# Transformer block with two FFNs, two attention branches and gated output

A Trainium2 kernel in Tile, and a series of changes to it. Each change is traced through the code, then its result is given.

Most fp32 matmul operands are split into an F32R high part and a remainder, and TensorE sums the products of the parts in PSUM banks drawn by tag. The FFN and gate projections use a seven-product block scheme: `up_order` lists products (n, m), `prep` splits the weight block four steps ahead, and `begin(s)` builds the activation combinations at fixed steps. SBUF tiles share tags with the slot counts in `BUFS`, and PSUM banks share the counts in `PSUM`, where "av" has one. Attention runs 16 heads in four steps each: `scores` makes two rows, and `apply`, two steps later, transposes the weights and multiplies by the values, with late work queued in lists. Order comes from data dependencies, from slots, and from `order` and `pe`, which chain instructions as written; the FFN stands in `with tc.manual_schedule():`.

## The inputs

The reference program's inputs, by name, type and shape:

~~~text
x: float32 [1, 1024, 1024]
p: float32 [1, 1, 1024, 256]
ffn1_norm: float32 [1, 1024]
ffn1_w_gate: float32 [1, 1024, 2816]
ffn1_w_up: float32 [1, 1024, 2816]
ffn1_w_down: float32 [1, 2816, 1024]
mix_norm: float32 [1, 1024]
w_in: float32 [1, 1024, 5128]
forget_bias: float32 [1, 8]
q_norm: float32 [1, 64]
k_norm: float32 [1, 64]
w_branch_fox: float32 [1, 512, 1024]
w_branch_sb: float32 [1, 512, 1024]
w_out: float32 [1, 1024, 1024]
ffn2_norm: float32 [1, 1024]
ffn2_w_gate: float32 [1, 1024, 2816]
ffn2_w_up: float32 [1, 1024, 2816]
ffn2_w_down: float32 [1, 2816, 1024]
ple_norm: float32 [1, 1024]
w_ple_gate: float32 [1, 1024, 1024]
w_ple_proj: float32 [1, 256, 1024]
~~~

## The kernel

This version passes the check below. Parts that the changes do not touch are left out, as marked.

~~~python
from contextlib import ExitStack
from itertools import chain as seq, islice
import types
import concourse.bass as bass
import concourse.tile as tile
from concourse import mybir
from concourse._compat import with_exitstack
from concourse.masks import make_identity
F32 = mybir.dt.float32
F32R = mybir.dt.float32r
BF16 = mybir.dt.bfloat16
AF = mybir.ActivationFunctionType
ALU = mybir.AluOpType
AX = mybir.AxisListType
NOSYNC = mybir.DependencyInfo(mybir.DependencyClass.NoSync, mybir.DependencyReason.DATA)
P = 128
S = 1024
D = 1024
FF = 2816
KD = D // P
NT = S // P
NF = FF // 256
HD = 64
NH = 8
EPS = 1e-6
BIG = 1e30
PSUM = {"sc": 3, "pt": 2, "av": 1, "pf": 2}
BUFS = {"X": 2, "H": 4, "RAW": 2, "WH": 3, "WL": 3, "T": 6, "GF": 2, "RN": 2,
        "Q": 2, "KH": 2, "KL": 2, "Y": 2, "PT": 4}
FQ, FK, FV, FL, SQ, SK, SV, GFOX, GSB = 0, 512, 1024, 1536, 1544, 2056, 2568, 3080, 4104
# ... lines 31 to 37 left out
):
    nc = tc.nc
    cp = ctx.enter_context(tc.tile_pool(name="const", bufs=1))
    st = ctx.enter_context(tc.tile_pool(name="stats", bufs=4))
    sb = ctx.enter_context(tc.tile_pool(name="sb", bufs=2))
    pp = ctx.enter_context(tc.tile_pool(name="pp", bufs=2, space=bass.MemoryType.PSUM))
    dp = ctx.enter_context(tc.tile_pool(name="dram", bufs=1, space=bass.MemoryType.DRAM))
    uid = [0]
    def nm(s):
        uid[0] += 1
        return f"{s}_{uid[0]}"
    def slot(tag, shape, dt=F32):
        pad = -shape[-1] % 16
        t = sb.tile([*shape[:-1], shape[-1] + pad], dt, tag=tag, bufs=BUFS[tag], name=nm(tag))
        return t[:, :, :shape[-1]] if pad else t
    def stat(shape, tag, bufs=4):
        return st.tile(shape, F32, tag=tag, bufs=bufs, name=nm(tag))
    ring = [0, 0, 0]
    def bank(tag):
        return pp.tile([P, 512], F32, tag=tag, bufs=PSUM[tag], name=nm("ps"))
    def ps1():
        ring[0] += 1
        return bank(("pt", "pf", "pt", "pf")[ring[0] % 4])
    def ps2():
        ring[1] += 1
        return bank(("sc", "sc", "sc", "av")[ring[1] % 4])
    last = {}
    manual = [False]
    def pe(ins):
        order("pe", ins)
    def order(key, ins):
        prev = last.get(key)
        if prev is not None and not manual[0]:
            tc.add_manual_dep(ins.ins, prev.ins.name, NOSYNC, reason="order")
        last[key] = ins
    def f(ap):
        return ap.bitcast(F32)
    def run(steps):
        for _ in steps:
            pass
    def weave(steps, side):
# ... lines 79 to 83 left out
        assert not side
    def split(hi, lo, src, eng_hi, eng_lo, ordered=False):
        a = nc.scalar.copy(hi, src) if eng_hi is nc.scalar else eng_hi.tensor_copy(hi, src)
        b = eng_lo.tensor_sub(lo, src, f(hi))
        if ordered:
            order("act" if eng_hi is nc.scalar else "dve", a)
            order("dve", b)
    def wload(pieces, nk, n, tags=("WH", "WL"), eng_lo=nc.gpsimd):
        return wsplit(wraw_load(pieces, nk, n), nk, n, tags, eng_lo)
    def wraw_load(pieces, nk, n, tag="RAW"):
# ... lines 94 to 99 left out
        return raw
    def wsplit(raw, nk, n, tags=("WH", "WL"), eng_lo=nc.gpsimd):
        hi = whigh(raw, nk, n, tags[0])
        return hi, wlow(raw, hi, nk, n, tags[1], eng_lo)
    def whigh(raw, nk, n, tag):
        hi = slot(tag, [P, nk, n], F32R)
        order("wh", nc.scalar.copy(hi[:], raw[:]))
        return hi
    def wlow(raw, hi, nk, n, tag, eng_lo=nc.gpsimd):
        lo = slot(tag, [P, nk, n], F32R)
        if nk == 1:
# ... lines 111 to 118 left out
    def kp(w):
        return w.rearrange("(k p) n -> p k n", p=P)
    identf = cp.tile([P, P], F32, name="identf")
    make_identity(nc, identf[:])
    mask_fox = cp.tile([P, P], F32, name="mask_fox")
    nc.gpsimd.memset(mask_fox[:], 0.0)
    nc.gpsimd.affine_select(mask_fox[:], mask_fox[:], [[-1, P]], ALU.is_ge, -BIG, base=0, channel_multiplier=1)
    mask_sb = cp.tile([P, P], F32, name="mask_sb")
    nc.gpsimd.memset(mask_sb[:], 0.0)
    nc.gpsimd.affine_select(mask_sb[:], mask_sb[:], [[-1, P]], ALU.is_ge, 1.0, base=-1, channel_multiplier=1)
    mhalf = cp.tile([P, 16], F32, name="mhalf")
    nc.vector.memset(mhalf[:], -0.5)
    ones1 = cp.tile([P, 1], F32, name="ones1")
    nc.vector.memset(ones1[:], 1.0)
    gains = cp.tile([P, 3, KD], F32, name="gains")
    xd = dp.tile([KD, P, S], F32, name="x_mid")
    pd = dp.tile([KD, P, S], F32, name="p_proj")
    yd = dp.tile([8, 2, P, S], F32, name="y_pairs")
    gd = dp.tile([16, P, S], F32, name="gates")
    fd = dp.tile([NH, S], F32, name="forget_sums")
    ad = [dp.tile([NF, P, 7, 512], F32, name=f"hidden_{i}") for i in range(2)]
    def scratch():
        return {"t": [slot("PT", [P, 2, 512]) for _ in range(2)], "n": 0}
    def norm_begin(X, i, half, q, tags=("Q", "Q", "KH", "KH")):
        return {"x": X, "g": gains[:, i, :], "half": half, "q": q, "tags": tags, "w": {}}
    def norm_sq(N, k, eng=nc.gpsimd):
# ... lines 145 to 178 left out
    def norm_mul(N, k):
        nc.vector.scalar_tensor_tensor(norm_at(N, k), N["x"][:, k, :], N["g"][:, k:k + 1], N["row"][:], ALU.mult, ALU.mult)
# ... lines 181 to 184 left out
    def norm_low(N, k, eng=nc.vector):
        B = N["B"][k // 4]
        eng.tensor_sub(B[:, 1, k % 4, :], N["x"][:, k, :], f(B[:, 0, k % 4, :]))
    def rows_begin(X, gB):
        return {"rows": True, "x": X, "g": gB, "h": {}, "r": {}}
    def spread(gB):
        ones = slot("T", [1, P])
        nc.vector.memset(ones[:], 1.0)
        banks = [bank("sc") for _ in range(2)]
        for i, ps in enumerate(banks):
            pe(nc.tensor.matmul(ps[:], ones[:], gB[0:1, i * 512:i * 512 + 512], start=True, stop=True))
        for i, ps in enumerate(banks):
            nc.vector.tensor_copy(gB[:, i * 512:i * 512 + 512], ps[:])
    zero = []
    def busy(n):
        if not zero:
            zero.append(slot("T", [P, 512], BF16))
            nc.vector.memset(zero[0][:], 0.0)
            return
        ps = bank("av")
        for _ in range(n):
            pe(nc.tensor.matmul(ps[:], zero[0][:, 0:P], zero[0][:], start=True, stop=True))
    def rows_stat(N, t, tag, first=False):
        xt = N["x"][:, t, :]
        h = N["h"][t] = slot(tag, [P, D])
        ss = stat([P, 1], "ss")
        rs = N["r"][t] = stat([P, 1], "rt", 8)
        nc.scalar.activation(h[:], xt, AF.Square, scale=D ** -0.5, accum_out=ss[:])
        if first:
            nc.scalar.activation(ss[:], ss[:], AF.Copy, bias=EPS)
        else:
            nc.gpsimd.tensor_scalar(ss[:], ss[:], EPS, None, ALU.add)
        nc.gpsimd.tensor_tensor(rs[:], ss[:], mhalf[:, 0:1], ALU.pow)
    def rows_mul(N, t):
        nc.vector.scalar_tensor_tensor(N["h"][t][:], N["x"][:, t, :], N["r"].pop(t)[:], N["g"][:], ALU.mult, ALU.mult)
# ... lines 220 to 224 left out
    def rows_high(N, t, new_bank):
        cs = slice(t * P, (t + 1) * P)
        N["v"] = N.get("v", {})
        N["v"][t] = [turn(N["h"][t], b, new_bank()) for b in range(2)]
        for b in range(2):
            nc.scalar.copy(N["B"][b][:, 0, :, cs], N["v"][t][b])
    def rows_low(N, t):
        cs = slice(t * P, (t + 1) * P)
        for b, v in enumerate(N["v"].pop(t)):
            nc.vector.tensor_sub(N["B"][b][:, 1, :, cs], v, f(N["B"][b][:, 0, :, cs]))
    def claim(t):
        nc.vector.memset(t[:, 0, 0:1], 0.0)
    def finished(X, dst, half, k):
        if k % 2:
            nc.sync.dma_start(dst[k - 1:k + 1, :, half * 512:half * 512 + 512].rearrange("k p n -> p k n"), X[half][:, k - 1:k + 1, :])
    def load_res(X, src, half, b):
        nc.sync.dma_start(X[half][:, 4 * b:4 * b + 4, :], src[4 * b:4 * b + 4, :, half * 512:half * 512 + 512].rearrange("k p n -> p k n"))
# ... lines 242 to 334 left out
    HOMES = {"12": ("T",) * 4, 3: "H", 5: "X", 6: "H", 7: ("T",) * 4, 4: "X"}
    UP_TAGS = {"raw": {0: ("GF", "RN"), 1: ("WH", "WH"), 2: ("RAW", "RAW"), 3: ("WH", "WH"), 4: ("KH", "KL")}, "sum": {1: "WH", 2: "KL", 3: "KL"}, "hl": ("WL", "WL", "WL", "KL") + ("PT",) * 4 + ("WL", "WL", "WL", "PT"), "B": HOMES}
    PR = ((0, 0, (0, 0)), (1, 1, (0, 0)), (4, 2, (0, 1)), (3, 3, (1, 1)), (6, 4, (0, 1)), (5, 5, (1, 1)), (2, 6, (1, 0)))
# ... lines 338 to 346 left out
    def make_down(wdown, hid, chunks, scale, sum_tags):
        D_ = {}
        OP = {}
        A_ = {}
        groups = [None, None]
        def pairs(c):
            j0, j1 = chunks[c]
            return [(j, min(j + 2, j1)) for j in range(j0, j1, 2)]
# ... lines 355 to 361 left out
        def wd_sub(o, a, b):
            for x_, y_, z_ in zip(o, a, b):
                nc.vector.tensor_sub(x_, y_, z_)
        def wd_sums(c, m):
            if m == 1:
                D_[c, "t1"] = [slot(sum_tags[0], [P, 2, 512])[:, 0:j1 - j0, :] for j0, j1 in pairs(c)]
                wd_sub(D_[c, "t1"], D_[c, 0, 1], D_[c, 0, 0])
            elif m == 2:
                D_[c, "t2"] = [slot(sum_tags[1], [P, 2, 512])[:, 0:j1 - j0, :] for j0, j1 in pairs(c)]
                wd_sub(D_[c, "t2"], D_[c, 1, 1], D_[c, "t1"])
            elif m == 3:
                wd_sub(D_[c, 0, 1], D_[c, 1, 1], D_[c, 0, 1])
            else:
                wd_sub(D_[c, 1, 0], D_[c, 1, 0], D_[c, "t2"])
        def load_hid(c, i, held=None):
            raw = A_[c, i] = []
            tags = (("GF", "RN"), ("KH", "KL"), ("Q", "Q"))[(7 * c + i) % 3]
# ... lines 379 to 393 left out
        def prep(c, i):
            wt = D_[c, *((0, 0), (1, 0), ("t2",), ("t1",), (1, 1), (0, 1), (1, 0))[i]]
            for which, src in ((1, wt), (0, A_.pop((c, i), ()))):
                k = 0
                for s in src:
                    k = operand(c, i, which, k, s)
            if c + 1 < len(chunks):
                if i == 3:
                    wd_block(c + 1, 0, 0, ("WH", "WH"))
                    wd_block(c + 1, 1, 0, (("RAW", "RAW"), ("WL", "WL"))[(c + 1) % 2])
                elif i == 5:
                    wd_block(c + 1, 0, 1, ("T", "T"))
                    wd_block(c + 1, 1, 1, ("T", "T"))
        def product(c, i, X):
            g = 0 if i in (0, 2, 5, 6) else 1
            fresh = i in (0, 1, 3)
            if fresh:
                groups[g] = [bank(t) for t in (("sc", "sc", "sc", "av"), ("pt", "pf", "pt", "pf"))[g]]
            act, wt = OP.pop((c, i))
            nk = chunks[c][1] - chunks[c][0]
            half, d = PR[i][2]
            def matmuls(t):
                n = 0
                for a, b in ((0, 0), (0, 1), (1, 0)):
                    for k in range(nk):
                        pe(nc.tensor.matmul(groups[g][t][:], wt[:, b, k, t * P:(t + 1) * P], act[:, a, k, :], start=(fresh and n == 0), stop=(i in (6, 1, 4) and n == 3 * nk - 1), skip_group_check=True))
                        n += 1
            def evict(t):
                xs = X[half][:, d * 4 + t, :]
                if scale == 1.0:
                    nc.vector.tensor_add(xs, groups[g][t][:], xs)
                else:
                    nc.vector.scalar_tensor_tensor(xs, groups[g][t][:], scale, xs, ALU.mult, ALU.add)
            return matmuls, evict
        def sums(c, i):
            if c and i < 2 or i in (3, 4):
                wd_sums(c, (1, 2, None, 3, 4)[i])
        return types.SimpleNamespace(sums=sums, wd_block=wd_block, wd_sums=wd_sums, load_hid=load_hid, operand=operand, prep=prep, product=product, chunks=chunks)
    def up_order(nm_, rows=False):
        seqn = [(2, 1), (1, 5), (2, 2), (1, 6), (2, 6), (1, 7), (2, 5), (1, 3), (2, 7), (1, 4)]
        if rows:
            seqn.insert(-1, (3, 1))
        for n in range(3, nm_ - 1):
            seqn += [(n, 1)][rows and n == 3:] + [(n - 1, 4), (n, 2), (n - 1, 3), (n, 6), (n, 5), (n, 7)]
        n = nm_ - 1
        return seqn + [(n, 1), (n - 1, 4), (n, 2), (n, 6), (n, 5), (n, 7), (n - 1, 3), (n, 3), (n, 4)]
    def make_up(N, src, nm_, tags, first_fn, first_done=None, over=None):
        B = {}
        W, hls, E = {}, {}, {}
        turns = {"hl": 0}
        def load(n):
            W[n] = {"r": [slot(t, [P, 4, 256]) for t in tags["raw"].get(n, (("WH", "WH"), ("KH", "KL"))[n % 2])]}
            for kh in range(2):
                nc.sync.dma_start(W[n]["r"][kh][:], src(n)[:, 4 * kh:4 * kh + 4, :])
        def part(n, m):
            r = W[n]["r"]
            one, two = slice(0, P), slice(P, 256)
            if m == 6 or m == 5 and "s" in W[n]:
                return W[n]["s"][:, m - 5]
            return {1: r[0][:, :, one], 5: r[0][:, :, two], 7: r[0][:, :, two], 2: r[1][:, :, one], 3: r[1][:, :, one], 4: r[1][:, :, two]}[m]
        def plain(f_, half, parts=(0, 1), out=True):
            if parts[0] == 0:
                bank_of["plain", f_] = bank(("pt", "pf")[f_])
            ps = bank_of["plain", f_]
            i = 12 * parts[0]
# ... lines 459 to 466 left out
        def silu(f_, half):
# ... lines 468 to 470 left out
            if first_done is not None and half:
                first_done(0, f_, E[0][f_])
        def sums(n, eng=nc.gpsimd, split_=False):
            a21 = part(n, 5)
            W[n]["s"] = slot(tags["sum"].get(n, "RAW"), [P, 2, 4, P])
# ... lines 476 to 479 left out
        def third_sum(n, eng):
            eng.tensor_sub(part(n, 7), part(n, 1), part(n, 7))
        def last_sum(n, eng=nc.gpsimd):
            eng.tensor_sub(part(n, 2), part(n, 2), part(n, 6))
        def prep(n, m, eng=nc.vector):
            if m == (2 if n == 3 else 1) and n > 2:
                sums(n, nc.vector if n == 3 else nc.gpsimd)
            k = turns["hl"]
            turns["hl"] += 1
            tag = tags["hl"][k] if k < len(tags["hl"]) else tags.get("cycle", ("WL", "WL", "WL", "Q", "Q", "PT"))[k % 6]
            hl = hls[n, m] = slot(tag, [P, 2, 4, P], F32R)
            split(hl[:, 0], hl[:, 1], part(n, m), nc.scalar, eng)
            if m == 2 and n > 2:
                last_sum(n)
            if m == 3:
                if n + 2 < nm_:
                    load(n + 2)
                elif over is not None:
                    over(n + 2 - nm_)
        bank_of = {}
        def product(n, m, cols=slice(0, 512)):
            key = (n, {1: "b", 6: "b", 7: "b", 4: "b", 2: "a", 5: "d", 3: "d"}[m])
            if m in (1, 2, 5):
# ... lines 503 to 519 left out
        def right(t, b, k):
            if isinstance(t, list):
                return t[2 * b + k // 2][:, k % 2, :]
            return t[:, b, k, :]
        def rows():
            return "rows" in N[0]
        def cut(t, a, j):
            return t[:, a, :, j * P:(j + 1) * P] if rows() else t[:, a, j:j + 1, :]
# ... lines 528 to 534 left out
        def high(m, j, src):
            for ks, hi in pieces(m, 0, j):
                nc.scalar.copy(hi, src[:, ks] if len(src.shape) == 3 and src.shape[1] > 1 else src)
        def low(m, j, src, eng=nc.vector):
            for (ks, hi), (_, lo) in zip(pieces(m, 0, j), pieces(m, 1, j)):
                eng.tensor_sub(lo, src[:, ks] if src.shape[1] > 1 else src, f(hi))
        C = {}
# ... lines 542 to 546 left out
        def h0(j, i):
            return N[0]["x"][:, 4 * i + j:4 * i + j + 1, :]
# ... lines 549 to 584 left out
        def combo_l(j):
            low(5, j, diff(j))
# ... lines 587 to 600 left out
        def combo_d(j):
            if rows():
                nc.vector.tensor_sub(w(j, 0), f(cut(B[2], 0, j)), w(j, 1))
                nc.vector.tensor_add(w(j, 0), w(j, 0), f(cut(B[2], 1, j)))
            else:
                nc.vector.tensor_sub(w(j, 0), h0(j, 1), w(j, 1))
        def combo_e(j):
            if j == 0:
                B[4] = home(4)
            high(4, j, w(j, 0))
            low(4, j, w(j, 0))
        def begin(s):
            if s == 0:
                sums(2, nc.vector, True)
            elif s == 1:
                for q in range(4):
                    combo_s(q, 7)
            elif s == 2:
                last_sum(1, nc.vector)
            elif s == 3:
                third_sum(2, nc.vector)
            elif s == (8 if rows() else 7):
                last_sum(2, nc.vector)
            d_at, e_at = ((3, 4, 5, 6), (6, 7, 8, 9)) if rows() else ((2, 2, 5, 5), (5, 6, 7, 8))
            for j in range(4):
                if s == d_at[j]:
                    combo_d(j)
            for j in range(4):
                if s == e_at[j]:
                    combo_e(j)
        return types.SimpleNamespace(a=combo_a, b=combo_b, t=combo_t, l=combo_l, u=combo_u, s=combo_s, load=load, prep=prep, sums=sums, last_sum=last_sum, plain=plain, silu=silu, product=product, begin=begin, E=E, B=B, bank_of=bank_of)
    def ffn(N, wg, wu, wd, resid, hid, tags, entry, tail):
        wsrc = [kp(w[0]) for w in (wg, wu)]
        wdown = wd[0].rearrange("(j k p) n -> k p j n", k=2, p=P)
        LA = 4
        nm_ = 2 * NF
        seqn = up_order(nm_, "w" in tags)
        U = make_up(N, lambda n: wsrc[n % 2][:, :, n // 2 * 256:n // 2 * 256 + 256], nm_, tags, AF.Silu)
        E = U.E
        def evict(n, m, ps):
            up, j = n % 2, n // 2
            if m == 1:
                E[n] = [slot(t, [P, 2, 512]) for t in tags.get("E", {}).get(n, (("GF", "RN"), ("Y", "Y"))[up])]
            e1, e2 = E[n]
            if m == 1:
                nc.scalar.copy(e1[:, 0, :], ps[:])
            elif m == 6:
                nc.scalar.copy(e1[:, 1, :], ps[:])
            elif m == 7:
                nc.scalar.copy(e2[:, 1, :], ps[:])
                nc.vector.tensor_add(e2[:, 1, :], e2[:, 1, :], U.bank_of[n, "d"][:])
            elif m == 2:
                nc.vector.tensor_add(e1[:, 0, :], e1[:, 0, :], ps[:])
            elif m == 3:
                nc.vector.tensor_add(e1[:, 1, :], e1[:, 1, :], ps[:])
            if not up:
                if m == 7:
                    nc.scalar.activation(e2[:, 1, :], e2[:, 1, :], AF.Silu)
                elif m == 4:
                    nc.scalar.activation(e2[:, 0, :], ps[:], AF.Silu)
                elif m == 3:
                    nc.scalar.activation(e1[:], e1[:], AF.Silu)
                return
            g1, g2 = E[n - 1]
            if m == 7:
                nc.vector.tensor_mul(g2[:, 1, :], g2[:, 1, :], e2[:, 1, :])
            elif m == 4:
                nc.vector.tensor_mul(g2[:, 0, :], g2[:, 0, :], ps[:])
                nc.sync.dma_start(hid[j, :, 1:3, :], g2[:])
            elif m == 3:
                nc.vector.tensor_mul(g1[:], g1[:], e1[:])
                nc.sync.dma_start(hid[j, :, 0, :], g1[:, 0, :])
# ... lines 673 to 678 left out
        with tc.manual_schedule():
# ... lines 680 to 700 left out
            X = [slot("X", [P, KD, 512]) for _ in range(2)][::-1]
# ... lines 702 to 736 left out
        manual[0] = False
    def wload_nat(w, cols, tags=(("WH", "WL"), ("WH", "WL")), eng_lo=nc.gpsimd):
        n = sum(b - a for a, b in cols)
        return [wload([kp(w)[:, 4 * kh:4 * kh + 4, a:b] for a, b in cols], 4, n, tags[kh], eng_lo) for kh in range(2)]
    ALT = (("T", "GF"), ("T", "RN"))
    win = w_in[0]
    hT = []
    lfs = cp.tile([P, NT, NH], F32, name="log_f")
    NAT = (("WH", "WL"), ("WH", "WL"))
    def mix_nat(cols, tags):
        n = sum(b - a for a, b in cols)
        return [wload([kp(win)[:, 4 * kh:4 * kh + 4, a:b] for a, b in cols], 4, n, tags[kh]) for kh in range(2)]
# ... lines 749 to 763 left out
    def add_load(cell, fn):
        cell["i"] = len(loads)
        loads.append([cell, fn])
# ... lines 767 to 772 left out
    def fill_bank():
        return bank("pf")
    def wide_bank():
        ring[2] += 1
        return bank(("pf", "sc", "av", "sc", "pf", "sc")[ring[2] % 6])
# ... lines 778 to 792 left out
    def fox_qk_units(pair, cell, tags=NAT, sq_tag="PT", new_bank=fill_bank):
        add_load(cell, lambda: mix_nat([(FQ + pair * P, FQ + pair * P + P), (FK + pair * P, FK + pair * P + P)], tags))
        def unit(t):
# ... lines 796 to 802 left out
            N = cell["n"][half]
# ... lines 804 to 815 left out
    def new_stacks():
        return slot("Q", [P, S], F32R), slot("KH", [P, S], F32R), slot("KL", [P, S], F32R)
    def fill_stacks(stacks, ps, cs, gain=None):
        Q, KH, KL = stacks
# ... lines 820 to 828 left out
    def fox_stack_units(cell, hh, out_cell, new_bank=fill_bank, pause=1.5):
        def unit(half):
# ... lines 831 to 833 left out
            N = cell["n"][half]
# ... lines 835 to 852 left out
    raw_gates = []
    def g_units(m, new_bank=fill_bank, raw=False):
        cell = {}
        if raw:
# ... lines 857 to 865 left out
    def p_units(d, pT, new_bank):
        cell = {}
        add_load(cell, lambda: wload([kp(w_ple_proj[0])[:, :, d * 512:d * 512 + 512]], 2, 512))
        def fetch():
            weights(cell, 1)
            for k in range(2):
# ... lines 872 to 923 left out
    def forget_sums(run):
# ... lines 925 to 927 left out
        nc.gpsimd.affine_select(tri, ones, [[1, P]], ALU.is_ge, 0.0, base=0, channel_multiplier=-1)
        ps = [bank("sc"), bank("sc")]
        for i in range(NT):
            o = ps[i // 4][0:NH, (i % 4) * P:(i % 4 + 1) * P]
            if i:
                pe(nc.tensor.matmul(o, run[:, i - 1, :], ones, start=True, stop=False))
            pe(nc.tensor.matmul(o, lfs[:, i, :], tri, start=(i == 0), stop=True))
        fs = slot("PT", [NH, 2, 512])
        for i in range(2):
            nc.scalar.activation(fs[:, i, :], ps[i][0:NH, :], AF.Copy, scale=-1.0)
        nc.sync.dma_start(fd[:], fs[:].rearrange("p a b -> p (a b)"))
    def seg(n):
        return (1, n) if n <= 512 else (2, n // 2)
    def scan(*args):
        order("dve", nc.vector.tensor_tensor_scan(*args))
    def pop(upto=None):
        n = 1 + (len(pend) > 5)
        while pend and (n if upto is None else pend[0][:2] <= upto):
            pend.pop(0)[2]()
            n -= 1
    pend, late = [], []
    def flush():
        while late:
            late.pop(0)()
    def scores(step, fill):
        step["pr"] = []
        Q, KH, KL = step["st"]["st"]
        fox = step["fox"]
        def row(i):
            n = (i + 1) * P
            na, w = seg(n)
            d0 = n - P
            T = slot("T", [P, S])
            if fox:
                m = stat([P, 3], "m")
                l = stat([P, 1], "l")
                fb = step["fb"]["t"]
                nc.gpsimd.tensor_add(T[:, d0:n], fb[:, d0:n], mask_fox[:])
                nm_ = 0
            else:
                G = slot(("GF", "RN")[i % 2], [P, S])
            for a in range(na) if fox else range(na - 1, -1, -1):
                c0, c1 = a * w, (a + 1) * w
                ps = bank("sc")
                q = Q[:, i * P:(i + 1) * P]
                pe(nc.tensor.matmul(ps[:, :w], q, KH[:, c0:c1], start=True, stop=False))
# ... lines 974 to 986 left out
            else:
# ... lines 988 to 1005 left out
                pend.sort(key=lambda e: e[:2])
            step["pr"].append(T)
            fill()
        for i in (2 * step["c"], 2 * step["c"] + 1):
            pop((step["id"] - 2, 0))
            pop()
            flush()
            row(i)
            yield
    def apply(step, fill):
        c = step["c"]
        v2 = step["v"]["v"]
        hd = step["head"] % 4
        av = bank("av")
        pts = {}
        def transposes(kpair):
            width = 512 if kpair < c else 384
            ps = bank("pt")
            for kb in (2 * kpair, 2 * kpair + 1):
                for j in range(2):
                    if kb == 2 * c + 1 and j == 0:
                        continue
                    col = (kb % 2) * 256 + (j * P if kb < 2 * c + 1 else 0)
                    pe(nc.tensor.transpose(ps[:, col:col + P], step["pr"][j][:, kb * P:(kb + 1) * P], identf[:]))
            pt = slot("PT", [P, 2, 512], F32R)
            high = nc.scalar.copy(pt[:, 0, :width], ps[:, :width])
            if not step["fox"]:
                order("act", high)
            pts[kpair] = pt
            def low():
                ins = nc.vector.tensor_sub(pt[:, 1, :width], ps[:, :width], f(pt[:, 0, :width]))
                if not step["fox"]:
                    order("dve", ins)
            return low
        def values(kpair):
            pt = pts[kpair]
            mm = []
            for kb in (2 * kpair, 2 * kpair + 1):
                for b in range(2):
                    c0 = (kb % 2) * 256
                    if kb < 2 * c + 1:
                        mm.append((av[:, 0:256], v2[:, kb, hd, :], pt[:, b, c0:c0 + 256]))
                    else:
                        mm.append((av[:, P:256], v2[:, kb, hd, :], pt[:, b, c0:c0 + P]))
            if kpair == c:
                mm = [mm[0], mm[2], mm[3], mm[1]]
            for i, (o, lh, r) in enumerate(mm):
                pe(nc.tensor.matmul(o, lh, r, start=(kpair == c and i == 0), stop=(kpair == 0 and i == 3)))
        def turn_and_scan(kpair):
            low = transposes(kpair)
            pop()
            pop((step["id"], 2 - kpair))
            low()
            flush()
            fill()
        pop((step["id"], 1 - c))
        turn_and_scan(c)
        yield
        for kpair in range(c - 1, -1, -1):
            turn_and_scan(kpair)
            if kpair + 2 <= c:
                values(kpair + 2)
            yield
        if c:
            values(1)
        fill()
        fill()
        values(0)
        Y = step["y"]
        hh = step["head"] % 2
        ys = Y["t"][hh * HD:(hh + 1) * HD, c * 256:(c + 1) * 256]
        nc.scalar.copy(ys, av[HD:P, :256])
        def add():
            ins = nc.vector.tensor_add(ys, av[0:HD, :256], ys)
            if not step["fox"]:
                order("dve", ins)
            if hh == 1 and c % 2 and not step["last"]:
                cs = slice(c // 2 * 512, c // 2 * 512 + 512)
                hi = slot("PT", [P, 512], F32R)
                a = nc.scalar.copy(hi[:], Y["t"][:, cs])
                b = nc.vector.tensor_sub(Y["t"][:, cs].bitcast(F32R), Y["t"][:, cs], f(hi[:]))
                if not step["fox"]:
                    order("act", a)
                    order("dve", b)
                nc.sync.dma_start(yd[Y["idx"], 0][:, cs], f(hi[:]))
                nc.sync.dma_start(yd[Y["idx"], 1][:, cs], Y["t"][:, cs])
        late.append(add)
    FOX_PAIRS = [2, 3, 0, 1]
    mx = {}
    NG = 6
    def mix_start():
        mx["v"], mx["qk"] = {}, {}
        mx["u1"] = v_units(FV + 256, NH, mx["v"], wide_bank)
        tags = (("T", "Y"), ("T", "Y"))
        mx["u2"] = fox_qk_units(FOX_PAIRS[0], mx["qk"], tags, "KH", wide_bank)
        q0 = FOX_PAIRS[0] * P
        pieces = [[kp(win)[:, 4 * kh:4 * kh + 4, a:a + n] for a, n in cols] for cols in (((FV + 256, 256 + NH),), ((FQ + q0, P), (FK + q0, P))) for kh in range(2)]
        raws = {}
        N, Xs = [], []
        def gate_out(n, i, e):
            nc.sync.dma_start(gd[2 * n + i].rearrange("p (h n) -> p h n", h=2), e[:])
        def load_qk(i):
            if i == 0:
                raws["qk"] = [wraw_load(pieces[2 + kh], 4, 256, ("KH", "KL")[kh]) for kh in range(2)]
        cycle = ("WL", "WL", "WL", "Q", "Q", "PT")
        hl = ["WL", "WL", "WL", "KL"] + ["PT"] * 4 + ["WL", "WL", "WL", "PT"]
        hl += [cycle[k % 6] for k in range(12, 7 * NG - 6)] + ["WL", "WH", "WH", "Q"]
        tags_g = {"raw": UP_TAGS["raw"], "sum": UP_TAGS["sum"], "hl": hl,
                  "B": {"12": "H", 3: "H", 5: "X", 6: ("T",) * 4, 7: ("T", "T", "Y", "Y"), 4: "X"}}
        F = make_up(N, lambda n: kp(win)[:, :, GFOX + n * 256:GFOX + n * 256 + 256], NG, tags_g, AF.Sigmoid, gate_out, load_qk)
        E = F.E
        def evict(n, m, ps):
            if m == 1:
                E[n] = [slot(t, [P, 2, 512]) for t in ("GF", "RN")]
            e1, e2 = E[n]
            if m == 1:
                nc.scalar.copy(e1[:, 0, :], ps[:])
            elif m == 6:
                nc.scalar.copy(e1[:, 1, :], ps[:])
            elif m == 7:
                nc.scalar.copy(e2[:, 1, :], ps[:])
                nc.vector.tensor_add(e2[:, 1, :], e2[:, 1, :], F.bank_of[n, "d"][:])
                nc.scalar.activation(e2[:, 1, :], e2[:, 1, :], AF.Sigmoid)
            elif m == 2:
                nc.vector.tensor_add(e1[:, 0, :], e1[:, 0, :], ps[:])
            elif m == 3:
                nc.vector.tensor_add(e1[:, 1, :], e1[:, 1, :], ps[:])
                nc.scalar.activation(e1[:], e1[:], AF.Sigmoid)
                gate_out(n, 0, e1)
            elif m == 4:
                nc.scalar.activation(e2[:, 0, :], ps[:], AF.Sigmoid)
                gate_out(n, 1, e2)
        F.evict = evict
        def begin(i, X):
            if not Xs:
                Xs.extend(X)
            up_begin(N, X, 0, F, i)
        def end():
            up_first(N, F)
            seqn = up_order(NG)
            L = len(seqn)
# ... lines 1147 to 1164 left out
    def attention():
# ... lines 1166 to 1169 left out
        def fst(h, *to):
            return fox_stack_units(qk[h // 2], h % 2, stacks[h], *to)
        def sst(h):
            return sb_stack_units(h - 8, stacks[h])
# ... lines 1174 to 1230 left out
        for h in range(16):
# ... lines 1232 to 1241 left out
            gens = [u[1] for u in fill[h]]
            def take(last=False):
                state[0] += total * share[state[2]] / (7, 8, 5, 6)[state[2]]
                while gens and (last or state[1] < state[0]):
                    cost = next(gens[0], None)
                    if cost is None:
                        gens.pop(0)
                    else:
                        state[1] += cost
            for c in range(4):
                load_y(*Y_AT.get((h, c), ()))
                step = {"fox": fox, "c": c, "head": head, "st": stacks[h], "v": v, "y": ys[h // 2], "last": h == 15, "id": 4 * h + c}
                if fox:
                    step["fb"] = fbs[h]
                state[2] = c
                rows = scores(step, take)
                turns = apply(prev.pop(0), take) if len(prev) == 2 else iter(())
                next(rows)
                run(islice(turns, (1, 2, 1, 1)[c]))
                run(rows)
                run(turns)
                prev.append(step)
            take(True)
        rest = seq(*[g for _, g in fox_branch[5:]])
        for step in prev:
            run(apply(step, lambda: run(islice(rest, 6))))
        flush()
        run(rest)
        yt = ys[7]["t"]
        for half in range(2):
            cs = slice(half * 512, half * 512 + 512)
            split(yT[1][0][:, 3, cs], yT[1][1][:, 3, cs], yt[:, cs], nc.scalar, nc.vector)
    yT = []
    A = []
    Y_AT = {(13, 0): (0, 0, range(4)), (14, 2): (0, 1, range(4)), (15, 0): (1, 0, range(4, 6)), (15, 1): (1, 1, range(4, 6)), (15, 2): (1, 0, (6,)), (15, 3): (1, 1, (6,))}
    def load_y(g=None, b=None, ks=()):
        if g is None:
            return
        if len(yT) == g:
            yT.append([None, None])
        if yT[g][b] is None:
            yT[g][b] = slot("H" if g or b else "X", [P, 4, S], F32R)
        for k in ks:
            nc.sync.dma_start(f(yT[g][b][:, k % 4, :]), yd[k, b])
    def branch_steps(ps, g, m, half, w):
        i = 0
# ... lines 1288 to 1292 left out
    def gated(dst, ps, gate, m, half):
        nc.sync.dma_start(dst, gd[gate * KD + m, :, half * 512:half * 512 + 512])
        nc.vector.tensor_mul(dst, dst, ps[:])
    def fox_branch_units():
# ... lines 1297 to 1299 left out
        def unit(m, half):
            if half == 0:
                A.append(slot(("Q", "KH", "KL", "Y", "GF")[m], [P, S]))
            a = A[m]
            ps = bank("pf")
            yield from branch_steps(ps, 0, m, half, weights(cells[m]))
            gated(a[:, half * 512:half * 512 + 512], ps, 0, m, half)
        return [(12 * 0.216, unit(m, half)) for m in range(5) for half in range(2)]
    N = []
    xs = x[0].rearrange("(k p) n -> k p n", p=P)
    def first_entry(F):
        X = [slot("X", [P, 4, D]) for _ in range(2)]
        def load_x(t):
            nc.sync.dma_start(X[t // 4][:, t % 4, :], x_rows[0, t * P:(t + 1) * P, :])
        load_x(0)
        nc.scalar.activation(stat([P, 1], "ss")[:], mhalf[:, 0:1], AF.Silu)
        gB = slot("PT", [P, D])
        nc.scalar.dma_start(gB[0:1, :], ffn1_norm[0].unsqueeze(0))
        N.append(rows_begin(X[0], gB))
        N.append(rows_begin(X[1], gB))
        N[0]["B"] = [slot("H", [P, 2, 4, 512], F32R) for _ in range(2)]
        busy(0)
        busy(8)
        spread(N[0]["g"])
        for t in range(1, 4):
            load_x(t)
        F.load(0)
        for t in range(4, NT):
            load_x(t)
        F.load(1)
        for i, gain in enumerate((mix_norm, ffn2_norm, ple_norm)):
            nc.sync.dma_start(gains[:, i, :], gain[0])
        for t in range(4):
            rows_stat(N[0], t, ("PT", "WL", "WL", "PT")[t], True)
            rows_mul(N[0], t)
        busy(10)
        rows_high(N[0], 0, ps1)
        rows_high(N[0], 1, ps1)
        rows_low(N[0], 0)
        F.prep(0, 1)
        rows_high(N[0], 2, ps2)
        rows_low(N[0], 1)
        rows_high(N[0], 3, ps2)
        rows_low(N[0], 2)
        rows_stat(N[1], 0, "Y")
# ... lines 1345 to 1348 left out
        rows_mul(N[1], 0)
        rows_stat(N[1], 2, "PT")
        rows_mul(N[1], 1)
        F.prep(0, 5)
        rows_stat(N[1], 3, "PT")
        F.prep(0, 4)
        F.plain(0, 0, (1,), False)
# ... lines 1356 to 1387 left out
        for fn in (F.u, lambda j: F.s(j, 6)):
            for j in range(2):
                fn(j)
        F.prep(2, 2)
        F.plain(1, 1)
        for fn in (F.u, lambda j: F.s(j, 6)):
            for j in range(2, 4):
                fn(j)
        F.prep(1, 6)
    tags = {"raw": {1: ("KH", "KL")}, "sum": {}, "w": ("Q", "Q", "KH", "KL"), "E": {3: ("T", "T")}, "hl": ("WL", "WL", "WL", "WH") + ("PT",) * 4 + ("WL", "WL", "WL", "PT", "WL", "WL", "WL", "WH", "Q", "PT"), "B": {"12": "X", 3: ("T",) * 4, 5: "H", 6: "H", 7: "X", 4: "X"}}
    ffn(N, ffn1_w_gate, ffn1_w_up, ffn1_w_down, xs, ad[0], tags, first_entry, mix_start())
    gqk = cp.tile([P, 1], F32, name="gqk")
    nc.sync.dma_start(gqk[0:HD, :], q_norm[0].unsqueeze(1))
    nc.sync.dma_start(gqk[HD:P, :], k_norm[0].unsqueeze(1))
    nc.vector.tensor_scalar(gqk[0:HD, :], gqk[0:HD, :], HD ** -0.5, None, ALU.mult)
    attention()
    od = dp.tile([4, P, 7, 512], F32, name="branch_sums")
    xm = dp.tile([KD, P, S], F32, name="x_mix")
    xe = dp.tile([KD, P, S], F32, name="x_end")
    for m in range(5, KD):
        w = wload([kp(w_branch_fox[0])[:, :, m * P:(m + 1) * P]], 4, P)
        A.append(slot(("RN", "Q", "KH")[m - 5], [P, S]))
        for half in range(2):
            ps = bank(("sc", "sc", "sc", "pf", "pt", "pf")[2 * (m - 5) + half])
            run(branch_steps(ps, 0, m, half, w))
            gated(A[m][:, half * 512:half * 512 + 512], ps, 0, m, half)
    oproj = make_down(w_out[0].rearrange("(j k p) n -> k p j n", k=2, p=P), od, [(0, 4)], 1.0, ("WH", "PT"))
    Xm = [slot("X", [P, KD, 512]) for _ in range(2)][::-1]
    gs = {}
# ... lines 1417 to 1448 left out
    N = []
# ... lines 1450 to 1480 left out
    def ple_start():
        N, Xs, T = [], [], {}
        tags_p = {"raw": UP_TAGS["raw"], "sum": UP_TAGS["sum"], "hl": UP_TAGS["hl"], "cycle": ("WL", "WL", "WL", "PT", "PT", "PT"),
                  "B": {"12": "H", 3: "H", 5: "X", 6: ("T",) * 4, 7: "H", 4: "X"}}
        def fetch(n, i, tag, x=False):
            t = T[(n, i, "x") if x else (n, i)] = slot(tag, [P, 2, 512])
            nc.sync.dma_start(t[:], (xe if x else pd)[2 * n + i].rearrange("p (h n) -> p h n", h=2))
        def finish(n, i, h=slice(0, 2), cols=slice(0, 512), add_in_dma=True):
            e = E[n][i][:, h, cols]
            nc.vector.tensor_mul(e, e, T[n, i][:, h, cols])
            if add_in_dma:
                nc.gpsimd.dma_start(e, xe[2 * n + i].rearrange("p (h n) -> p h n", h=2)[:, h, cols], accum_op=ALU.add)
            else:
                nc.vector.tensor_add(e, e, T[n, i, "x"][:, h, cols])
                store(n, i, h, cols)
        def store(n, i, h=slice(0, 2), cols=slice(0, 512)):
            nc.sync.dma_start(out[0, (2 * n + i) * P:(2 * n + i + 1) * P, :].rearrange("p (h n) -> p h n", h=2)[:, h, cols], E[n][i][:, h, cols])
        F = make_up(N, lambda n: kp(w_ple_gate[0])[:, :, n * 256:n * 256 + 256], 4, tags_p, AF.Sigmoid)
        E = F.E
        h0, h1 = slice(0, 1), slice(1, 2)
        def evict(n, m, ps):
            if m == 1:
                E[n] = [slot(t, [P, 2, 512]) for t in ({2: ("Y", "Y"), 3: ("KH", "KH")}.get(n, ("GF", "RN")))]
            e1, e2 = E[n]
            if m == 1:
                nc.scalar.copy(e1[:, 0, :], ps[:])
            elif m == 6:
                nc.scalar.copy(e1[:, 1, :], ps[:])
            elif m == 7:
                nc.scalar.copy(e2[:, 1, :], ps[:])
                nc.vector.tensor_add(e2[:, 1, :], e2[:, 1, :], F.bank_of[n, "d"][:])
                nc.scalar.activation(e2[:, 1, :], e2[:, 1, :], AF.Sigmoid)
            elif m == 2:
                nc.vector.tensor_add(e1[:, 0, :], e1[:, 0, :], ps[:])
                if n == 3:
                    nc.scalar.activation(e1[:, 0, :], e1[:, 0, :], AF.Sigmoid)
            elif m == 3:
                nc.vector.tensor_add(e1[:, 1, :], e1[:, 1, :], ps[:])
                hs = h1 if n == 3 else slice(0, 2)
                nc.scalar.activation(e1[:, hs], e1[:, hs], AF.Sigmoid)
            elif m == 4:
                nc.scalar.activation(e2[:, 0, :], ps[:], AF.Sigmoid)
        F.evict = evict
        late = (slice(0, 512), False)
        AT = {6: [(fetch, 1, 0, "Q"), (fetch, 1, 1, "WH")], 7: [(finish, 0, 0)], 8: [(finish, 0, 1), (fetch, 3, 0, "Q", True), (fetch, 2, 1, "T")],
              9: [(fetch, 3, 0, "T"), (fetch, 3, 1, "KL", True)], 10: [(finish, 1, 0)], 11: [(finish, 1, 1), (fetch, 3, 1, "Q"), (store, 0, 0)], 12: [(store, 0, 1)],
              13: [(finish, 2, 1), (fetch, 2, 0, "RAW"), (fetch, 2, 0, "RAW", True)], 14: [(finish, 3, 0, h0, *late), (store, 1, 0)], 15: [(store, 1, 1)],
              16: [(finish, 3, 1, h1, *late)], 17: [(store, 2, 1), (finish, 2, 0, slice(0, 2), *late), (finish, 3, 0, h1, *late)]}
        def begin(i, X):
            if not Xs:
                Xs.extend(X)
            up_begin(N, X, 2, F, i)
        def end():
            fetch(0, 0, "T")
            fetch(0, 1, "T")
            up_first(N, F)
            seqn = up_order(4)
            for s, (n, m) in enumerate(seqn[:-1]):
                evict(n, m, F.product(n, m))
                F.begin(s)
                if s + 4 < len(seqn):
                    F.prep(*seqn[s + 4])
                for fn, *args in AT.get(s, ()):
                    fn(*args)
            for cols in (slice(0, 256), slice(256, 512)):
                ps = F.product(3, 4, cols)
                nc.scalar.activation(E[3][1][:, 0, cols], ps[:, cols], AF.Sigmoid)
# ... lines 1548 to 1550 left out
_INS = ["x", "x_rows", "p", "ffn1_norm", "ffn1_w_gate", "ffn1_w_up", "ffn1_w_down", "mix_norm", "w_in",
        "forget_bias", "q_norm", "k_norm", "w_branch_fox", "w_branch_sb", "w_out", "ffn2_norm",
        "ffn2_w_gate", "ffn2_w_up", "ffn2_w_down", "ple_norm", "w_ple_gate", "w_ple_proj"]
_OUTS = [((1, 1024, 1024), "float32")]
def kernel(**inputs):
# ... lines 1556 to 1562 left out
    for name in _INS:
# ... lines 1564 to 1570 left out
        args.append(nc.dram_tensor(f"in_{name}_dram", a.shape, _mybir.dt.from_np(a.dtype), kind="ExternalInput").ap())
    for i, (shape, dtype) in enumerate(_OUTS):
        dt = _mybir.dt.from_np(_np.dtype(dtype))
        args.append(nc.dram_tensor(f"out_{i}_dram", shape, dt, kind="ExternalOutput").ap())
# ... lines 1575 to 1580 left out
~~~

## The check

Each version is built for the chip and then run in the instruction-level simulator with its race detector on. The run must end, and the outputs must be finite and agree with the reference within bounds. A version can fail by a data race (a PSUM bank conflict among them), a semaphore race, a deadlock, NaN or inf, wrong values, a read of memory that it has not written, or a refusal by the build. The simulator fills memory that was never written with NaN and refuses most reads of bytes that still belong to an earlier tile. Tile gives a tile its slot at its first write; tiles of one tag take their slots in the order in which the code first writes them, while other ready work may be reordered; a deadlock over slots is found when the kernel is built.

## Change 1, to the kernel above

~~~diff
--- before.py
+++ after.py
@@ -634,7 +634,7 @@
         wdown = wd[0].rearrange("(j k p) n -> k p j n", k=2, p=P)
         LA = 4
         nm_ = 2 * NF
-        seqn = up_order(nm_, "w" in tags)
+        seqn = up_order(nm_)
         U = make_up(N, lambda n: wsrc[n % 2][:, :, n // 2 * 256:n // 2 * 256 + 256], nm_, tags, AF.Silu)
         E = U.E
         def evict(n, m, ps):
~~~

The change makes `ffn` call `up_order(nm_)` without the `rows` argument, so the first FFN takes product (1, 4) before (3, 1), while the step numbers in `begin` stay as they were. Two things are to be checked: whether every quarter of `B[4]` is written by `combo_e` before product (1, 4) reads it, and whether the reordered `prep` calls still draw `hl` slots that are free by then.

Without `rows`, `up_order` leaves (1, 4) at index 9 and puts (3, 1) at index 10; the kernel above had them the other way round. `first_entry` builds `N` with `rows_begin`, so `begin` still takes `e_at` as `(6, 7, 8, 9)` and `combo_e(3)` falls in step 9. The step loop, as `ple_start` writes it, issues `evict(n, m, F.product(n, m))`, then `F.begin(s)`, then the `prep`. For the order without rows, `e_at` ends at 8, one step ahead of index 9. Here product and combo share step 9, and the product comes first.

`prep` picks its tag by `turns["hl"]`, a count of calls. Swapping two calls leaves the same tag at the same step, read by the product of the same step, so the `hl` slots hold.

Product (1, 4) therefore reads `B[4]` with three quarters written. `B[4]` sits in tag "X", whose two slots held earlier tiles, so the fourth quarter's bytes still belong to one of those. The simulator refuses that read; a chip would multiply old data.

Verdict: it reads memory that it has not written, or goes out of bounds.

Result: the version read memory that it had not written, or went out of bounds.

~~~text
RuntimeError: Attempt to read data for sbuf tensor X_109_700 (id: 91) accessed memory that's potentially conflicting with
  - X_58_308 (line 51, id: 57)
~~~

## Change 2, to the kernel above

~~~diff
--- before.py
+++ after.py
@@ -946,9 +946,13 @@
             pend.pop(0)[2]()
             n -= 1
     pend, late = [], []
+    held = []
     def flush():
-        while late:
-            late.pop(0)()
+        for call in [late.pop(0) for _ in late[:]]:
+            call()
+    def settle():
+        while held:
+            held.pop(0)()
     def scores(step, fill):
         step["pr"] = []
         Q, KH, KL = step["st"]["st"]
@@ -1070,26 +1074,30 @@
             values(1)
         fill()
         fill()
-        values(0)
         Y = step["y"]
         hh = step["head"] % 2
         ys = Y["t"][hh * HD:(hh + 1) * HD, c * 256:(c + 1) * 256]
-        nc.scalar.copy(ys, av[HD:P, :256])
         def add():
             ins = nc.vector.tensor_add(ys, av[0:HD, :256], ys)
             if not step["fox"]:
                 order("dve", ins)
             if hh == 1 and c % 2 and not step["last"]:
-                cs = slice(c // 2 * 512, c // 2 * 512 + 512)
-                hi = slot("PT", [P, 512], F32R)
-                a = nc.scalar.copy(hi[:], Y["t"][:, cs])
-                b = nc.vector.tensor_sub(Y["t"][:, cs].bitcast(F32R), Y["t"][:, cs], f(hi[:]))
-                if not step["fox"]:
-                    order("act", a)
-                    order("dve", b)
-                nc.sync.dma_start(yd[Y["idx"], 0][:, cs], f(hi[:]))
-                nc.sync.dma_start(yd[Y["idx"], 1][:, cs], Y["t"][:, cs])
-        late.append(add)
+                late.append(parts)
+        def parts():
+            cs = slice(c // 2 * 512, c // 2 * 512 + 512)
+            hi = slot("PT", [P, 512], F32R)
+            a = nc.scalar.copy(hi[:], Y["t"][:, cs])
+            b = nc.vector.tensor_sub(Y["t"][:, cs].bitcast(F32R), Y["t"][:, cs], f(hi[:]))
+            if not step["fox"]:
+                order("act", a)
+                order("dve", b)
+            nc.sync.dma_start(yd[Y["idx"], 0][:, cs], f(hi[:]))
+            nc.sync.dma_start(yd[Y["idx"], 1][:, cs], Y["t"][:, cs])
+        def rest():
+            values(0)
+            nc.scalar.copy(ys, av[HD:P, :256])
+            late.append(add)
+        held.append(rest)
     FOX_PAIRS = [2, 3, 0, 1]
     mx = {}
     NG = 6
@@ -1257,6 +1265,7 @@
                 rows = scores(step, take)
                 turns = apply(prev.pop(0), take) if len(prev) == 2 else iter(())
                 next(rows)
+                settle()
                 run(islice(turns, (1, 2, 1, 1)[c]))
                 run(rows)
                 run(turns)
@@ -1264,8 +1273,11 @@
             take(True)
         rest = seq(*[g for _, g in fox_branch[5:]])
         for step in prev:
+            settle()
             run(apply(step, lambda: run(islice(rest, 6))))
-        flush()
+        settle()
+        while late:
+            flush()
         run(rest)
         yt = ys[7]["t"]
         for half in range(2):
~~~

The change defers each `apply` step's `values(0)` and copy into `ys` to `held`, run by `settle` after the next step's first row, and moves the `yd` stores into a later `parts` call. Two things are to be checked: whether each `yd` store is issued before the `load_y` that reads it, and whether `av` and `pts[0]` finish their deferred reads and writes before later work needs their slots.

A step's `id` is 4h + c, and its `apply` runs two iterations later. Its `rest` waits in `held` until `settle()` in iteration id + 3. The next `apply` then reaches `turn_and_scan(c)`, whose `flush` runs `add`; a second `flush`, in another `turn_and_scan` or before the second row, runs `parts`. The stores therefore go out in iteration id + 3. The closest load is `(15, 2)`, iteration 62, of `yd[6, 0]`. Its pair, h = 12 and 13, ends with step 55, stored in iteration 58. Pair 7 is split straight from `ys[7]["t"]`.

`PSUM["av"]` is 1. `settle()` issues `values(0)` and the copy before the next `apply` starts, and that `apply` issues `add`, the bank's last reader, before any of its own `values` calls. Every access to the old bank thus precedes the new bank's first write. `pts[0]` takes one of four `PT` slots and is read before the next step's transposes. The closing loop settles before each `apply` and once after, and `while late` empties the list before `yt` is split.

Verdict: it passes the check.

Result: the version passed the check.

## Change 3, to the kernel above

~~~diff
--- before.py
+++ after.py
@@ -429,12 +429,10 @@
             if c and i < 2 or i in (3, 4):
                 wd_sums(c, (1, 2, None, 3, 4)[i])
         return types.SimpleNamespace(sums=sums, wd_block=wd_block, wd_sums=wd_sums, load_hid=load_hid, operand=operand, prep=prep, product=product, chunks=chunks)
-    def up_order(nm_, rows=False):
+    def up_order(nm_):
         seqn = [(2, 1), (1, 5), (2, 2), (1, 6), (2, 6), (1, 7), (2, 5), (1, 3), (2, 7), (1, 4)]
-        if rows:
-            seqn.insert(-1, (3, 1))
         for n in range(3, nm_ - 1):
-            seqn += [(n, 1)][rows and n == 3:] + [(n - 1, 4), (n, 2), (n - 1, 3), (n, 6), (n, 5), (n, 7)]
+            seqn += [(n, 1), (n - 1, 4), (n, 2), (n - 1, 3), (n, 6), (n, 5), (n, 7)]
         n = nm_ - 1
         return seqn + [(n, 1), (n - 1, 4), (n, 2), (n, 6), (n, 5), (n, 7), (n - 1, 3), (n, 3), (n, 4)]
     def make_up(N, src, nm_, tags, first_fn, first_done=None, over=None):
@@ -619,22 +617,20 @@
                 last_sum(1, nc.vector)
             elif s == 3:
                 third_sum(2, nc.vector)
-            elif s == (8 if rows() else 7):
+            elif s == 7:
                 last_sum(2, nc.vector)
-            d_at, e_at = ((3, 4, 5, 6), (6, 7, 8, 9)) if rows() else ((2, 2, 5, 5), (5, 6, 7, 8))
             for j in range(4):
-                if s == d_at[j]:
+                if s == (j + 2 if rows() else 2 + j // 2):
                     combo_d(j)
-            for j in range(4):
-                if s == e_at[j]:
-                    combo_e(j)
+            if 3 < s < 8:
+                combo_e(s - 4)
         return types.SimpleNamespace(a=combo_a, b=combo_b, t=combo_t, l=combo_l, u=combo_u, s=combo_s, load=load, prep=prep, sums=sums, last_sum=last_sum, plain=plain, silu=silu, product=product, begin=begin, E=E, B=B, bank_of=bank_of)
     def ffn(N, wg, wu, wd, resid, hid, tags, entry, tail):
         wsrc = [kp(w[0]) for w in (wg, wu)]
         wdown = wd[0].rearrange("(j k p) n -> k p j n", k=2, p=P)
         LA = 4
         nm_ = 2 * NF
-        seqn = up_order(nm_, "w" in tags)
+        seqn = up_order(nm_)
         U = make_up(N, lambda n: wsrc[n % 2][:, :, n // 2 * 256:n // 2 * 256 + 256], nm_, tags, AF.Silu)
         E = U.E
         def evict(n, m, ps):
@@ -946,9 +942,13 @@
             pend.pop(0)[2]()
             n -= 1
     pend, late = [], []
+    held = []
     def flush():
-        while late:
-            late.pop(0)()
+        for call in [late.pop(0) for _ in late[:]]:
+            call()
+    def settle():
+        while held:
+            held.pop(0)()
     def scores(step, fill):
         step["pr"] = []
         Q, KH, KL = step["st"]["st"]
@@ -1319,7 +1319,7 @@
         N.append(rows_begin(X[1], gB))
         N[0]["B"] = [slot("H", [P, 2, 4, 512], F32R) for _ in range(2)]
         busy(0)
-        busy(8)
+        busy(6)
         spread(N[0]["g"])
         for t in range(1, 4):
             load_x(t)
@@ -1332,7 +1332,7 @@
         for t in range(4):
             rows_stat(N[0], t, ("PT", "WL", "WL", "PT")[t], True)
             rows_mul(N[0], t)
-        busy(10)
+        busy(4)
         rows_high(N[0], 0, ps1)
         rows_high(N[0], 1, ps1)
         rows_low(N[0], 0)
@@ -1394,7 +1394,7 @@
             for j in range(2, 4):
                 fn(j)
         F.prep(1, 6)
-    tags = {"raw": {1: ("KH", "KL")}, "sum": {}, "w": ("Q", "Q", "KH", "KL"), "E": {3: ("T", "T")}, "hl": ("WL", "WL", "WL", "WH") + ("PT",) * 4 + ("WL", "WL", "WL", "PT", "WL", "WL", "WL", "WH", "Q", "PT"), "B": {"12": "X", 3: ("T",) * 4, 5: "H", 6: "H", 7: "X", 4: "X"}}
+    tags = {"raw": {1: ("KH", "KL")}, "sum": {}, "w": ("Q", "Q", "KH", "KL"), "hl": ("WL", "WL", "WL", "WH") + ("PT",) * 4 + ("WL", "WL", "WL", "PT"), "B": {"12": "X", 3: ("T",) * 4, 5: "H", 6: "H", 7: "X", 4: "X"}}
     ffn(N, ffn1_w_gate, ffn1_w_up, ffn1_w_down, xs, ad[0], tags, first_entry, mix_start())
     gqk = cp.tile([P, 1], F32, name="gqk")
     nc.sync.dma_start(gqk[0:HD, :], q_norm[0].unsqueeze(1))
@@ -1523,7 +1523,7 @@
         F.evict = evict
         late = (slice(0, 512), False)
         AT = {6: [(fetch, 1, 0, "Q"), (fetch, 1, 1, "WH")], 7: [(finish, 0, 0)], 8: [(finish, 0, 1), (fetch, 3, 0, "Q", True), (fetch, 2, 1, "T")],
-              9: [(fetch, 3, 0, "T"), (fetch, 3, 1, "KL", True)], 10: [(finish, 1, 0)], 11: [(finish, 1, 1), (fetch, 3, 1, "Q"), (store, 0, 0)], 12: [(store, 0, 1)],
+              9: [(fetch, 3, 0, "T")], 10: [(finish, 1, 0)], 11: [(finish, 1, 1), (fetch, 3, 1, "Q"), (store, 0, 0)], 12: [(store, 0, 1), (fetch, 3, 1, "GF", True)],
               13: [(finish, 2, 1), (fetch, 2, 0, "RAW"), (fetch, 2, 0, "RAW", True)], 14: [(finish, 3, 0, h0, *late), (store, 1, 0)], 15: [(store, 1, 1)],
               16: [(finish, 3, 1, h1, *late)], 17: [(store, 2, 1), (finish, 2, 0, slice(0, 2), *late), (finish, 3, 0, h1, *late)]}
         def begin(i, X):
~~~

The change gives `ffn` the common `up_order`, moves `combo_d` and `combo_e` to earlier steps, shortens `tags` and the `busy` runs, snapshots `late` in `flush`, and moves one `fetch` to `GF`. Two things are to be checked: whether `combo_e` has filled `B[4]` and released the `Q` tiles of `w` before their next users, and whether a `GF` slot is free at the moved `fetch`.

In the common order (1, 4) has index 9. `combo_e(s - 4)` runs at steps 4 to 7, and each `combo_d(j)` stands at least two steps before its `combo_e(j)` in the first FFN, at step 2 or 3 elsewhere. All four quarters of `B[4]` are written at least two steps before their product.

Ten splits precede the loop: four blocks of n = 0, (1, 1), (1, 2) and the first four of `seqn`. With `LA = 4`, step s draws turn 10 + s. Turns 15 and 16 take "Q" from the default cycle, at steps 5 and 6; `combo_e(0)` and `combo_e(1)` have read the two `w` tiles there at steps 4 and 5. `E[3]` writes `Y` at step 10, after `E[1]` is last read by (1, 3) at step 7.

`GF` has two slots. `store(0, 0)` at step 11 is the last access to `E[0][0]`; the moved fetch follows at step 12, and `finish(3, 1, ...)` reads it at step 16. `add` appends nothing to `late`, so the snapshot in `flush` changes nothing, and `held` stays empty.

Verdict: it passes the check.

Result: the version passed the check.

## Change 4, to the kernel above

~~~diff
--- before.py
+++ after.py
@@ -1394,7 +1394,7 @@
             for j in range(2, 4):
                 fn(j)
         F.prep(1, 6)
-    tags = {"raw": {1: ("KH", "KL")}, "sum": {}, "w": ("Q", "Q", "KH", "KL"), "E": {3: ("T", "T")}, "hl": ("WL", "WL", "WL", "WH") + ("PT",) * 4 + ("WL", "WL", "WL", "PT", "WL", "WL", "WL", "WH", "Q", "PT"), "B": {"12": "X", 3: ("T",) * 4, 5: "H", 6: "H", 7: "X", 4: "X"}}
+    tags = {"raw": {1: ("KH", "KL")}, "sum": {}, "w": ("Q", "Q", "KH", "KL"), "hl": ("WL", "WL", "WL", "WH") + ("PT",) * 4 + ("WL", "WL", "WL", "PT"), "B": {"12": "X", 3: ("T",) * 4, 5: "H", 6: "H", 7: "X", 4: "X"}}
     ffn(N, ffn1_w_gate, ffn1_w_up, ffn1_w_down, xs, ad[0], tags, first_entry, mix_start())
     gqk = cp.tile([P, 1], F32, name="gqk")
     nc.sync.dma_start(gqk[0:HD, :], q_norm[0].unsqueeze(1))
~~~

The change removes the `E` entry and the last six `hl` tags from the first FFN's `tags`, so `E[3]` uses `Y` and later weight splits follow the default cycle. Two things are to be checked: whether `E[1]` has its last access before `E[3]` first writes the `Y` slots, and whether `combo_e` has released the `w` tiles in `Q` before `prep` first writes `hl` tiles there.

For n = 1, `evict` reads `E[1]` last at (1, 3), step 7, in `nc.vector.tensor_mul(g1[:], g1[:], e1[:])`; (1, 4) touches only `g2` and `ps`. `E[3]` is first written at (3, 1), step 9, so the two `Y` slots are free.

`"w": ("Q", "Q", "KH", "KL")` fills both `Q` slots, and `combo_e(j)` reads `w(j, 0)` last, at steps 6 to 9. Ten splits precede the loop: four blocks of n = 0, (1, 1), (1, 2) and the first four of `seqn`. With `LA = 4`, step s draws turn 10 + s. The list now ends at turn 11, so turn 15, the `prep` of (3, 1) in step 5, takes cycle entry 15 % 6 = 3, "Q".

That tile's first write is `nc.scalar.copy(hi, src)` on ScalarE, under `with tc.manual_schedule():`, and it needs a `Q` slot. The first release needs `combo_e(0)` in step 6, whose `high` is another `nc.scalar.copy`, behind it. The Trainium skill, "TensorE: Matmul & The Clock Gate", calls that queue strict FIFO. Each copy waits for the other: deadlock.

Verdict: it deadlocks.

Result: the version deadlocked.

~~~text
DeadlockException: Deadlock detected!
Tile KL_105_644 (needed by I-646, InstDMACopy from kernel.py::447) is waiting for a slot of tag 'KL' of pool 'sb' (bufs=2); all of that tag's slots are held by KL_15_139, KL_75_407.
Tile Q_107_682 (needed by I-683, InstTensorCopy from kernel.py::86) is waiting for a slot of tag 'Q' of pool 'sb' (bufs=2); all of that tag's slots are held by Q_59_309, Q_62_329.
If the tiles on a line above must be live at the same time, raise bufs= for their tag or give some of them another tag.
  line 1575, in kernel: with _tile.TileContext(nc) as tc:
~~~

## Change 5, on top of change 2

~~~diff
--- before.py
+++ after.py
@@ -1273,9 +1273,8 @@
             take(True)
         rest = seq(*[g for _, g in fox_branch[5:]])
         for step in prev:
+            run(apply(step, lambda: run(islice(rest, 6))))
             settle()
-            run(apply(step, lambda: run(islice(rest, 6))))
-        settle()
         while late:
             flush()
         run(rest)
~~~

The change moves `settle()` in the closing loop of `attention` from before each `apply` to after it and drops the separate call after the loop. Two things are to be checked: whether the held `values(0)` and its `av` readers are issued before the next `apply` first writes the single `av` slot, and whether the held `pts[0]` keeps its `PT` slot without blocking that `apply`'s transposes.

After the main loop `prev` holds steps 62 and 63, and `held` holds the `rest` of step 61, whose `apply` ended in iteration 63 after that iteration's `settle()`. Step 61 has c = 1, so `values(1)` has already written its `av` bank, while `values(0)`, the copy into `ys` and `add` are not issued. `PSUM["av"]` is 1.

The closing loop now runs the whole `apply` of step 62 first. With c = 2, the pass `kpair` = 0 calls `values(2)`, the first write to step 62's own `av` bank, which needs the single slot. Step 61 gives it up only after `values(0)` and the copy, which `settle()` issues later, and `add`, which a `flush` issues after that. `pe` ties each matmul to the one issued before it, so `values(0)` of step 61 stands behind `values(2)` of step 62. The bank waits for matmuls that wait for the bank.

In `PT`, the held `pts[0]` takes one slot and step 62 makes three tiles before `values(2)`: four of four, so the transposes fit. The circle over `av` alone stops the build with a deadlock.

Verdict: it deadlocks.

Result: the version deadlocked.

~~~text
DeadlockException: Deadlock detected!
Tile X_2002_13321 (needed by I-13432, InstDMACopy from kernel.py::241) is waiting for a slot of tag 'X' of pool 'sb' (bufs=2); all of that tag's slots are held by X_1480_10222, X_1755_11906.
Tile Y_2042_13526 (needed by I-13527, InstDMACopy from kernel.py::359) is waiting for a slot of tag 'Y' of pool 'sb' (bufs=2); all of that tag's slots are held by Y_1821_12275, Y_1966_13057.
Tile WH_1991_13247 (needed by I-13248, InstTensorCopy from kernel.py::106) is waiting for a slot of tag 'WH' of pool 'sb' (bufs=3); all of that tag's slots are held by WH_1950_12959, WH_1969_13061, WH_1985_13209.
Tile ps_1958_13010 (needed by I-13072, InstMatmult from kernel.py::1057) is waiting for a slot of tag 'av' of pool 'pp' (bufs=1); all of that tag's slots are held by ps_1944_12939.
[cut]
~~~

## Change 6, on top of change 2

~~~diff
--- before.py
+++ after.py
@@ -1020,7 +1020,7 @@
         c = step["c"]
         v2 = step["v"]["v"]
         hd = step["head"] % 4
-        av = bank("av")
+        cell = []
         pts = {}
         def transposes(kpair):
             width = 512 if kpair < c else 384
@@ -1043,6 +1043,9 @@
             return low
         def values(kpair):
             pt = pts[kpair]
+            if not cell:
+                cell.append(bank("av"))
+            av = cell[0]
             mm = []
             for kb in (2 * kpair, 2 * kpair + 1):
                 for b in range(2):
@@ -1078,7 +1081,7 @@
         hh = step["head"] % 2
         ys = Y["t"][hh * HD:(hh + 1) * HD, c * 256:(c + 1) * 256]
         def add():
-            ins = nc.vector.tensor_add(ys, av[0:HD, :256], ys)
+            ins = nc.vector.tensor_add(ys, cell[0][0:HD, :256], ys)
             if not step["fox"]:
                 order("dve", ins)
             if hh == 1 and c % 2 and not step["last"]:
@@ -1095,7 +1098,7 @@
             nc.sync.dma_start(yd[Y["idx"], 1][:, cs], Y["t"][:, cs])
         def rest():
             values(0)
-            nc.scalar.copy(ys, av[HD:P, :256])
+            nc.scalar.copy(ys, cell[0][HD:P, :256])
             late.append(add)
         held.append(rest)
     FOX_PAIRS = [2, 3, 0, 1]
@@ -1273,9 +1276,8 @@
             take(True)
         rest = seq(*[g for _, g in fox_branch[5:]])
         for step in prev:
+            run(apply(step, lambda: run(islice(rest, 6))))
             settle()
-            run(apply(step, lambda: run(islice(rest, 6))))
-        settle()
         while late:
             flush()
         run(rest)
~~~

The change creates the `av` tile in the first `values` call of a step, through `cell`, and in the closing loop calls `settle()` after each `apply`. Two things are to be checked: whether `add` and `rest` always read the `cell[0]` that their own step's `values` wrote, and whether the previous step's held work on `av` is issued before the next `apply` first writes that tag's one slot.

`cell = []` is made in each call of `apply`, so `values`, `rest` and `add` of one step share one list. `rest` calls `values(0)` before it reads `cell[0]`, and `add` enters `late` only after that; with c = 0, `values(0)` itself appends the bank. Each step therefore reads its own bank.

A tile takes its slot at its first write, so moving `bank("av")` into `values` does not change when the slot is needed. In the main loop `settle()` stands before the next `apply`, whose first `flush` issues `add` ahead of any `values`. The closing loop differs. It starts with the `rest` of step 61 (c = 1) in `held`; that step's `values(1)` has filled the one `av` slot.

`apply` of step 62 (c = 2) then calls `values(2)`, which appends a second `av` tile and writes it. The slot is released only by step 61's `values(0)`, copy and `add`, none of which is issued before this `apply` ends. `pe` chains that `values(0)` behind the matmul of `values(2)`, which waits for the slot. One slot, one holder, and its remaining work queued behind the waiter: deadlock.

Verdict: it deadlocks.

Result: the version deadlocked.

~~~text
DeadlockException: Deadlock detected!
Tile X_2002_13321 (needed by I-13432, InstDMACopy from kernel.py::241) is waiting for a slot of tag 'X' of pool 'sb' (bufs=2); all of that tag's slots are held by X_1479_10221, X_1755_11906.
Tile Y_2042_13526 (needed by I-13527, InstDMACopy from kernel.py::359) is waiting for a slot of tag 'Y' of pool 'sb' (bufs=2); all of that tag's slots are held by Y_1821_12275, Y_1965_13056.
Tile WH_1991_13247 (needed by I-13248, InstTensorCopy from kernel.py::106) is waiting for a slot of tag 'WH' of pool 'sb' (bufs=3); all of that tag's slots are held by WH_1949_12958, WH_1968_13060, WH_1985_13209.
Tile ps_1970_13071 (needed by I-13072, InstMatmult from kernel.py::1060) is waiting for a slot of tag 'av' of pool 'pp' (bufs=1); all of that tag's slots are held by ps_1957_12998.
[cut]
~~~
